# A change to a kernel

A Trainium2 kernel in raw Bass. Each change is traced through the code before it is run; then its result is given, and at the end why.

## The inputs

From the reference program:

~~~python
D_MODEL = 2048
BATCH = 1
SEQ = 256
DEPTH = 2
HEAD_DIM = 128
MLA_HEADS = 4
MLA_Q_LORA = 512
MLA_KV_LORA = 256
MLA_NOPE = 128
MLA_ROPE = 64
MLA_V = 128
FOX_HEADS = 4
NSA_HEADS = 8
NSA_KV_GROUPS = 2
NSA_GQA = NSA_HEADS // NSA_KV_GROUPS
NSA_CMP_LEN = 32
NSA_CMP_STRIDE = 16
NSA_CMP_HIDDEN = 512
NSA_SLC_BLOCK = 64
NSA_TOPK = 16
NSA_WINDOW = 512
NSA_SLC_Q_BLOCK = 64
W_MLA = MLA_HEADS * MLA_V
W_FOX = FOX_HEADS * HEAD_DIM
W_NSA = NSA_HEADS * HEAD_DIM
D_MIX = W_MLA + W_FOX + W_NSA
NSA_KV = NSA_KV_GROUPS * HEAD_DIM
IN_SPLITS = (MLA_Q_LORA, MLA_KV_LORA, MLA_ROPE,
             W_FOX, W_FOX, W_FOX, FOX_HEADS,
             W_NSA, NSA_KV, NSA_KV, NSA_KV, NSA_KV, NSA_KV, NSA_KV, 3 * NSA_HEADS)
IN_COLS = sum(IN_SPLITS)
Q_BLOCK = 128
ROPE_THETA = 500000.0
PARTIAL_ROT = HEAD_DIM // 4
D_FF = 4 * D_MODEL
MAX_POS_OFFSET = 1024
EPS = 1e-6
NEG = -1e30
BIG = 1e30
kernel_name = 'hybrid_mla_fox_nsa_block'
f32 = jnp.float32
~~~

The reference program's inputs, by name, type and shape:

~~~text
x: float32 [1, 256, 2048]
c: float32 [1, 2048]
positions: int32 [1, 256]
ada_w: float32 [2, 2048, 12288]
ada_b: float32 [2, 12288]
norm_mix: float32 [2, 2048]
norm_mlp: float32 [2, 2048]
w_in: float32 [2, 2048, 4956]
fox_b_f: float32 [2, 4]
mla_q_norm: float32 [2, 512]
mla_w_uq: float32 [2, 512, 768]
mla_kv_norm: float32 [2, 256]
mla_w_ukv: float32 [2, 256, 1024]
nsa_pos_k: float32 [2, 32, 128]
nsa_pos_v: float32 [2, 32, 128]
nsa_cmp_k_w1: float32 [2, 4096, 512]
nsa_cmp_k_w2: float32 [2, 512, 128]
nsa_cmp_v_w1: float32 [2, 4096, 512]
nsa_cmp_v_w2: float32 [2, 512, 128]
out_norm: float32 [2, 2048]
w_out: float32 [2, 2048, 2048]
mlp_w1: float32 [2, 2048, 8192]
mlp_w2: float32 [2, 8192, 2048]
final_norm: float32 [2048]
~~~

## The kernel

This version passes the check below. Parts that the changes do not touch are left out, as marked.

~~~python
import numpy as np
from contextlib import ExitStack
import concourse.bass as bass
from concourse import mybir
F32 = mybir.dt.float32
F32R = mybir.dt.float32r
I32 = mybir.dt.int32
ALU = mybir.AluOpType
ACT = mybir.ActivationFunctionType
AX = mybir.AxisListType
P = 128
D = 2048
SEQ = 256
LAYERS = 2
KT = D // P
# ... lines 16 to 19 left out
MLA_SCALE = (128 + 64) ** -0.5
HEAD_SCALE = 128 ** -0.5
THETA = 500000.0
# ... lines 23 to 48 stand in the diff
FRONT = sum(NPIECES)
SUPERS = 4
MLP_CHUNKS = 8
SUPER = MLP_CHUNKS * 8
PIECES = FRONT + SUPERS * SUPER
RING = 4
PCHUNKS = (len(CHUNKS) + SUPERS * MLP_CHUNKS) // 2
assert FRONT % RING == 0 and SUPER % RING == 0 and len(CHUNKS) % 2 == 0
ADA_N = 1024
# ... lines 58 to 67 stand in the diff
STEPS_SIDE = {}
def pe_at(q, step):
    STEPS_PE.setdefault(q, []).append(step)
def side_at(q, step):
    STEPS_SIDE.setdefault(q, []).append(step)
# ... lines 73 to 118 stand in the diff
N1_PIECES["n1_0"], N1_PIECES["n1_1"] = [], list(range(4))
N1T = [f"n1_{k}" for k in range(8)]
N2T = [f"n2_{k}" for k in range(8)]
T_NAMES = N1T + [s[1] for q in range(FRONT) for s in STEPS_PE.get(q, []) if s[0] == "T"] + N2T
T_NO = {n: i for i, n in enumerate(T_NAMES)}
T_FRONT = len(T_NAMES)
T_SUPER = 9
# ... lines 126 to 133 stand in the diff
Y_LAST_T = {"nqa": "nqa1", "fq": "fq1", "fk": "fk1", "cq": "cq1", "ckv": "kr", "nqb": "nqb1", "uq0": "uq0r",
            "kc": "kcT", "uq1": "uq1r", "vc": "ks", "kv0": "k0", "vs": "kw", "kv1": "k1"}
for j in range(4):
# ... lines 137 to 142 left out
SPLIT_NAMES = [n for n in T_NAMES if n[:2] in ("n1", "n2") or n in
               ("cq0", "cq1", "ckv0", "kcT", "vcT", "ofox0", "ofox1", "omla0", "omla1",
                "onsa0", "onsa1", "onsa2", "onsa3")]
SPLIT_NO = {n: i for i, n in enumerate(SPLIT_NAMES)}
SPLIT_FRONT = len(SPLIT_NAMES)
SPLIT_LAYER = SPLIT_FRONT + SUPERS * 8
# ... lines 149 to 153 left out
DVE_PROLOGUE, DVE_FRONT, DVE_SUPER = 30, 260, 20
def trunk(nc, x, c, positions, inv_freq, ada_w, ada_b, norm_mix, norm_mlp, w_in, fox_b_f, mla_q_norm, mla_w_uq,
          mla_kv_norm, mla_w_ukv, nsa_pos_k, nsa_pos_v, cmp_k_w1, cmp_k_w2, cmp_v_w1, cmp_v_w2,
          out_norm, w_out, mlp_w1, mlp_w2, final_norm, out):
    with ExitStack() as ctx:
        def sb(name, shape, dt=F32):
            return ctx.enter_context(nc.sbuf_tensor(name, shape, dt))
        def sem(name):
            return ctx.enter_context(nc.semaphore(name))
        X = sb("X", [P, 2, D])
        hT_hi, hT_lo = sb("hT_hi", [P, KT, SEQ], F32R), sb("hT_lo", [P, KT, SEQ], F32R)
        uT_hi, uT_lo = sb("uT_hi", [P, KT, SEQ], F32R), sb("uT_lo", [P, KT, SEQ], F32R)
        w_raw = sb("w_raw", [P, RING, 2, 512])
        w_hi, w_lo = sb("w_hi", [P, RING, 2, 512], F32R), sb("w_lo", [P, RING, 2, 512], F32R)
        ada_raw = sb("ada_raw", [P, 2, ADA_N])
        ada_acc = sb("ada_acc", [P, ADA_N])
        ybuf = sb("ybuf", [P, 2, 2, 512])
        arena = sb("arena", [P, 12544])
        ident, ones, tri, causal = sb("ident", [P, P]), sb("ones", [P, P]), sb("tri", [P, P]), sb("causal", [P, P])
        gcols = sb("gcols", [P, LAYERS * GAINS + KT])
        bcols = sb("bcols", [P, LAYERS, 96])
        posT = sb("posT", [P, LAYERS, 2, 32])
        g = sb("g", [P, GAINS])
        ada_A = sb("ada_A", [P, 32])
        ada_B = sb("ada_B", [P, 64])
        mscale = sb("mscale", [P, KT])
        silu_c = sb("silu_c", [P, KT])
        bcur = sb("bcur", [P, 64])
# ... lines 182 to 187 stand in the diff
        Rsel = sb("Rsel", [32, P])
        I2 = sb("I2", [64, 32])
        bmask = sb("bmask", [P, 8])
# ... lines 191 to 200 left out
        cmx, csum = small[:, 112:128], small[:, 128:144]
        def area(at, n):
            return arena[:, at:at + n]
# ... lines 204 to 213 stand in the diff
        MK = area(4864, 1024).rearrange("p (h t) -> p h t", h=4)
        MV = area(5888, 1024).rearrange("p (m n) -> p m n", m=2)
        NQ = area(6912, 2048).rearrange("p (h t) -> p h t", h=8)
# ... lines 217 to 233 stand in the diff
        FNB = area(6912, 2048)
        O_FOX = area(0, 1024).rearrange("p (h m n) -> p h m n", h=4, m=2)
        O_MLA = area(3072, 1024).rearrange("p (h m n) -> p h m n", h=4, m=2)
        uflat_hi = uT_hi[:, :, :].rearrange("p k t -> p (k t)")
        uflat_lo = uT_lo[:, :, :].rearrange("p k t -> p (k t)")
# ... lines 239 to 244 stand in the diff
        bank_O = ctx.enter_context(nc.psum_tensor("bank_O", [P, 2, SEQ], F32))
        bank_T = ctx.enter_context(nc.psum_tensor("bank_T", [P, 2, SEQ], F32))
        T512 = bank_T[:, :, :].rearrange("p a t -> p (a t)")
        loaded = sem("loaded")
        packed = sem("packed")
        consts = sem("consts")
        raw_landed = [sem(f"raw_landed{i}") for i in range(RING)]
# ... lines 252 to 257 stand in the diff
        v_hi, split_done = sem("v_hi"), sem("split_done")
        x_landed, out_ready = sem("x_landed"), sem("out_ready")
        sumsq, meansq, rstd_done = sem("sumsq"), sem("meansq"), sem("rstd_done")
        rms_src = sem("rms_src")
        s_scores, s_max, s_exp = sem("s_scores"), sem("s_max"), sem("s_exp")
        s_pt, s_ptev, s_pv, s_oev = sem("s_pt"), sem("s_ptev"), sem("s_pv"), sem("s_oev")
        fz, fe, fl = sem("fz"), sem("fe"), sem("fl")
# ... lines 265 to 282 left out
        ada_dram = ada_w.rearrange("l k n -> (l k) n")
        x_dram = x.rearrange("a (m p) d -> p (a m) d", p=P)
        out_dram = out.rearrange("a (m p) d -> p (a m) d", p=P)
        def layer_t(l, n):
            return l * T_LAYER + T_PROLOGUE + n + 1
# ... lines 288 to 293 left out
        def v_half(n, t):
            return ybuf[:, n % 2, :, 256 * t:256 * t + 256]
        block = ctx.enter_context(nc.Block())
        @block.sync
        def _(sp):
# ... lines 299 to 308 left out
            sp.dma_start(rows[o:o + KT, 0, :], c[0].rearrange("(k p) -> k p", p=P)).then_inc(packed, 16)
# ... lines 310 to 312 left out
            sp.dma_start(rope_b[:, 32:64], inv_freq.broadcast_to([P, 32])).then_inc(loaded, 16)
            sp.dma_start(fbias[:, :, :].rearrange("p l h -> p (l h)"),
                         fox_b_f.rearrange("(a l) h -> a (l h)", a=1).broadcast_to([P, LAYERS * 4])).then_inc(loaded, 16)
# ... lines 316 to 327 stand in the diff
                    start = sp.snap(row * width)
                    src = weights.rearrange("k n -> (k n)")[bass.ds(start, nk * P * width)]
                    src = src.rearrange("(k n) -> k n", n=width)[:, col:col + n]
                else:
                    row, col = sp.snap(row), sp.snap(col)
                    src = weights[bass.ds(row, nk * P), bass.ds(col, n)]
                sp.wait_ge(lo_done, at + q + 1)
                sp.dma_start(w_raw[:, q % RING, 0:nk, 0:n], src.rearrange("(k p) n -> p k n", p=P)
                             ).then_inc(raw_landed[q % RING], 16)
            with sp.Fori(0, LAYERS) as l:
                for i, (name, w, c0, n, kts, per) in enumerate(CHUNKS):
                    for p in range(NPIECES[i]):
                        q = FIRST[i] + p
                        if w == "cw1":
# ... lines 342 to 355 stand in the diff
                with sp.Fori(0, SUPERS) as s:
                    for ch in range(MLP_CHUNKS):
                        for p in range(8):
                            q = ch * 8 + p
                            at = l * PIECES + FRONT + s * SUPER
# ... lines 361 to 373 left out
        def _(pool):
            n = 0
            gp = nc.gpsimd
            def link(ins):
                nonlocal n
                n += 1
                ins.then_inc(pool_own, 1)
                pool.wait_ge(pool_own, n)
            def select(out_, fill, base, pattern, mult, op=ALU.is_ge):
                link(gp.affine_select(out=out_, in_=out_, compare_op=op, fill=fill, base=base, pattern=pattern,
# ... lines 384 to 389 stand in the diff
            select(tri[:], 0.0, 0, [[1, P]], -1)
            link(gp.memset(causal[:], 0.0))
# ... lines 392 to 594 left out
        def _(dve):
            v = nc.vector
            own = [0, 0]
            def link(ins):
                own[0] += 1
                ins.then_inc(dve_own, 1)
                dve.wait_ge(dve_own, own[1] + own[0])
            def region(base, count):
                own[0], own[1] = 0, base
                return count
            def close(count):
                assert own[0] <= count, own
                if count > own[0]:
                    dve.sem_inc(dve_own, count - own[0])
            def bc(ap, axis, n):
                ap = ap.unsqueeze(axis)
                shape = list(ap.shape)
                shape[axis] = n
# ... lines 613 to 619 stand in the diff
                dve.wait_ge(t_full, 2 + l)
                v.tensor_copy(bcols[:, l, :], T512[:, 0:96]).then_inc(t_free, 1)
            dve.wait_ge(t_full, 4)
            v.tensor_copy(posT[:].rearrange("p l k s -> p (l k s)"), T512[:, 0:P]).then_inc(t_free, 1)
# ... lines 624 to 641 left out
            for target, quarter in ((cos, 0.25), (sin, 0.0)):
# ... lines 643 to 651 left out
                lim = float(np.float32(3.1415925))
                last = v.tensor_scalar(target[:], target[:], lim, -lim, ALU.min, ALU.max)
# ... lines 654 to 681 stand in the diff
                v.tensor_tensor(w_lo[:, q % RING, 0:nk, 0:n], w_raw[:, q % RING, 0:nk, 0:n],
                                w_hi[:, q % RING, 0:nk, 0:n].bitcast(F32), ALU.subtract).then_inc(lo_done, 1)
# ... lines 684 to 715 left out
            def evac(l, name):
# ... lines 717 to 770 left out
                elif name == "kc":
                    v.tensor_copy(y[:, :, 0:384], a_[:, :, 0:384]).then_inc(done, 1)
                    dve.wait_ge(done, l * PCHUNKS + i // 2 + 2)
                    rope_heads(y, 0, 3).then_inc(y_full, 1)
                elif name == "vc":
                    v.tensor_copy(y[:, :, :], a_[:, :, :]).then_inc(done, 1)
                    dve.wait_ge(done, l * PCHUNKS + i // 2 + 2)
# ... lines 778 to 783 stand in the diff
                        last = v.tensor_copy(MV[:, m, 256 * j:256 * j + 256].rearrange("p (h d) -> p h d", h=2),
                                             src[:, :, 128:256])
                    last.then_inc(y_full, 1)
                    dve.wait_ge(y_full, y_value(l, name))
                    dve.sem_inc(done, 1)
# ... lines 789 to 793 left out
                elif name == "vw":
                    v.tensor_copy(VW, a_[:, :, 0:256])
                    v.tensor_copy(gates.rearrange("p m h r -> p m (h r)"), a_[:, :, 256:280]).then_inc(done, 1)
                    dve.wait_ge(done, l * PCHUNKS + i // 2 + 2)
                    dve.sem_inc(gate_in, 1)
                    dve.wait_ge(gate_e, l + 1)
# ... lines 800 to 806 stand in the diff
                tmp = ybuf[:, 0]
                link(v.tensor_tensor(tmp[:, :, :], a_[:, :, :], bc(gate[:, 512 * j:512 * j + 512], 1, 2), ALU.mult))
                xs = X[:, :, 512 * j:512 * j + 512]
                v.tensor_tensor(xs, xs, tmp[:, :, :], ALU.add).then_inc(done, 1)
# ... lines 811 to 827 left out
            def t_out(l, name):
# ... lines 829 to 852 left out
                elif name in ("ofox0", "ofox1", "omla0", "omla1") or name.startswith("onsa"):
                    j = int(name[-1])
                    k0 = {"ofox": 4, "omla": 0, "onsa": 8}[name[:4]] + 2 * j
# ... lines 856 to 858 left out
                elif name.startswith("n1_") or name.startswith("n2_"):
                    k = int(name[3:])
                    if k % 2 == 0 and k + 2 < 8:
                        fill_norm(l, name[:2], k // 2 + 1)
                    sh = ada_A[:, 2 * k:2 * k + 2] if name[1] == "1" else ada_B[:, 16 + 2 * k:18 + 2 * k]
# ... lines 864 to 875 stand in the diff
                    v.tensor_copy(hx, T512[:, 0:128]).then_inc(t_free, 1)
                    dve.wait_ge(t_free, layer_t(l, T_NO[name]))
                    link(v.tensor_tensor(ht, hx, hx, ALU.mult))
                    link(v.tensor_scalar(ht, ht, 0.044715, 1.0, ALU.mult, ALU.add))
                    v.tensor_tensor(ht, ht, hx, ALU.mult).then_inc(gelu_in, 1)
# ... lines 881 to 942 left out
            def slot(l, s):
                e = SLOTS[s - 2] if s >= 2 else None
                if e is not None:
                    kind, h = UNITS[e]
# ... lines 947 to 949 left out
                        link(v.tensor_tensor(fac, fac, gates[:, :, h, 1 if kind == "slc" else 2], ALU.mult))
                    o = {"fox": O_FOX, "mla": O_MLA, "slc": ONSA, "win": ONSA}[kind]
                    for m in range(2):
                        if kind == "win":
                            ins = v.scalar_tensor_tensor(o[:, h, m, :], bank_O[:, m, 0:128], fac[:, m:m + 1],
                                                         o[:, h, m, :], ALU.mult, ALU.add)
# ... lines 956 to 962 stand in the diff
                    dve.wait_ge(s_scores, l * NU + u + 1)
                    link(v.tensor_tensor(bank_S[:, 0:3:2, :], bank_S[:, 0:3:2, :], bc(causal[:], 1, 2), ALU.add))
# ... lines 965 to 967 left out
            def side_piece(l, q):
                i = CHUNK_OF[q]
                lo(l * PIECES, q, CHUNKS[i][5], CHUNKS[i][3])
                for kind, what in STEPS_SIDE.get(q, []):
# ... lines 972 to 976 left out
                        norm_o(l, what)
                    elif kind == "evac":
# ... lines 979 to 990 stand in the diff
                v.tensor_copy(g_fb, fbias[:].rearrange("p l h -> p (l h)")[:, bass.ds(l * 4, 4)])
                v.tensor_copy(pos_l[:].rearrange("p k s -> p (k s)"),
# ... lines 993 to 1007 left out
                dve.wait_ge(acc_free[1], l * PCHUNKS + len(CHUNKS) // 2 + 1)
                dve.sem_inc(rms_src, 1)
                mean_square(l, "n2", D)
                fill_norm(l, "n2", 0)
# ... lines 1012 to 1049 stand in the diff
            for m in range(2):
                ins = v.scalar_tensor_tensor(X[:, m, :], X[:, m, :], rstd[:, m:m + 1], FNB, ALU.mult, ALU.mult)
            ins.then_inc(out_ready, 1)
        @block.tensor
        def _(pe):
            pe.sem_inc(piece_used, RING)
# ... lines 1056 to 1059 left out
            for n, rows in enumerate((LAYERS * GAINS + KT, 96, 96, P)):
                if n:
                    pe.wait_ge(t_free, n)
                pe.transpose(T512[:, 0:rows], diag[0:rows, n, 0:P], ident[0:rows, 0:rows]).then_inc(t_full, 1)
            def t_begin(t):
# ... lines 1065 to 1071 stand in the diff
            with pe.Fori(0, SUPERS) as b:
                ada_sum(b + PACKS, b * KT + KT)
            def product(a_, at, q, p, n, per, st_hi, st_lo, k0, first, last):
                pe.wait_ge(lo_done, at + q + 1 + RING)
                for k in range(per):
                    wh, wl = w_hi[:, q % RING, k, 0:n], w_lo[:, q % RING, k, 0:n]
                    kt = k0 + k
                    for m in range(2):
                        tok = slice(P * m, P * m + P)
                        o = a_[:, m, 0:n]
                        pe.matmul(o, st_hi[:, kt, tok], wh, start=first and k == 0, stop=False)
                        pe.matmul(o, st_lo[:, kt, tok], wh, start=False, stop=False)
                        mm = pe.matmul(o, st_hi[:, kt, tok], wl, start=False, stop=last and k == per - 1)
                mm.then_inc(piece_used, 1)
# ... lines 1086 to 1096 left out
            Y_SOURCE = {"nqa0": ("nqa", (0, 128)), "nqa1": ("nqa", (256,)), "fq0": ("fq", (0, 128)),
# ... lines 1098 to 1104 left out
            def t_in(l, name):
# ... lines 1106 to 1161 left out
                elif name == "cpt":
                    t_begin(t)
                    pe.wait_ge(cmp_p, l + 1)
                    for m in range(2):
                        mm = pe.transpose(T512[:, P * m:P * m + P], cs[:, P * m:P * m + P], ident[:])
# ... lines 1167 to 1172 left out
                else:
                    n = GATE_ROWS.index(name)
                    t_begin(t)
                    pe.wait_ge(diag_done, 8 * l + n + 1)
                    pe.matmul(T512, ones[:], diag[:, 2 + n % 2, :], start=True, stop=True).then_inc(t_full, 1)
            def scores(l, u):
# ... lines 1179 to 1188 stand in the diff
                    o = bank_S[:, 0, :] if m == 0 else bank_S[:, 1:3, :].rearrange("p a t -> p (a t)")
                    if kind == "fox":
# ... lines 1191 to 1197 stand in the diff
                        mm = pe.matmul(o, MQR[r:r + 64, h // 2, qt], MKR[r:r + 64, 0:keys], start=False, stop=True)
                    else:
                        k_ = KS if kind == "slc" else KW
                        mm = pe.matmul(o, NQ[:, h, qt], k_[:, h // 4, 0:keys], start=True, stop=True)
                mm.then_inc(s_scores, 1)
            def probs_t(l, u):
                pe.wait_ge(s_exp, l * NU + u + 1)
                if u:
                    pe.wait_ge(s_ptev, l * NU + u)
                for k in range(3):
                    mm = pe.transpose(bank_PT[:, k, :], Pb[:, u % 2, P * k:P * k + P], ident[:])
                mm.then_inc(s_pt, 1)
            def values(l, u):
                kind, h = UNITS[u]
# ... lines 1212 to 1221 stand in the diff
                pe.matmul(bank_O[:, 0, 0:P], pt[:, 0:P], v0, start=True, stop=True)
                pe.matmul(bank_O[:, 1, 0:P], pt[:, P:2 * P], v0, start=True, stop=False)
                pe.matmul(bank_O[:, 1, 0:P], pt[:, 2 * P:3 * P], v1, start=False, stop=True).then_inc(s_pv, 1)
            def slot(l, s):
# ... lines 1226 to 1230 left out
                    probs_t(l, SLOTS[s - 1])
            with pe.Fori(0, LAYERS) as l:
                t_in(l, "n1_0")
# ... lines 1234 to 1240 stand in the diff
                            if p + 1 < 8:
                                t_in(l, f"n1_{p + 1}")
                            pe.wait_ge(split_done, splits + SPLIT_NO[f"n1_{p}"])
                        if name == "uq0" and p == 0:
# ... lines 1245 to 1252 stand in the diff
                                pe.wait_ge(split_done, splits + SPLIT_NO[("kcT", "vcT")[j]])
                            pe.wait_ge(lo_done, l * PIECES + q + 1 + RING)
                            for k in range(2):
                                kt = (p % 16) * 2 + k
                                st = BLK[j][:, 64 * kt:64 * kt + P]
                                pe.matmul(a_[:, j, :], st, w_hi[:, q % RING, k, :], start=kt == 0, stop=False)
                                mm = pe.matmul(a_[:, j, :], st, w_lo[:, q % RING, k, :], start=False, stop=kt == 31)
                            mm.then_inc(piece_used, 1)
# ... lines 1261 to 1268 stand in the diff
                            else:
                                slot(l, what)
                for name in N2T:
                    t_in(l, name)
                with pe.Fori(0, SUPERS) as s:
                    at = l * PIECES + FRONT + s * SUPER
                    t0 = l * T_LAYER + T_PROLOGUE + T_FRONT + s * T_SUPER
                    for ch in range(MLP_CHUNKS):
                        a_ = acc[ch % 2]
# ... lines 1278 to 1298 left out
def kernel(**inputs):
# ... lines 1300 to 1304 left out
    for name in _INS:
        a = freq if name == "inv_freq" else np.ascontiguousarray(inputs[name])
        arrays[f"in_{name}"] = a
        args.append(nc.dram_tensor(f"in_{name}", a.shape, mybir.dt.from_np(a.dtype), kind="ExternalInput").ap())
    args.append(nc.dram_tensor("result", (1, SEQ, D), F32, kind="ExternalOutput").ap())
# ... lines 1310 to 1312 left out
~~~

## The check

Each version is built for the chip and then run in the instruction-level simulator with its race detector on. The run must end, and the outputs must be finite and agree with the reference within bounds. A version can fail by a data race, a semaphore race, a deadlock, NaN or inf, wrong values, a read of memory that it has not written, or a refusal by the build. The simulator fills memory that was never written with NaN and refuses most reads of bytes that still belong to an earlier tile.

## Change 1, to the kernel above

~~~diff
--- before.py
+++ after.py
@@ -23,26 +23,33 @@
 TWO_PI = 2 * np.pi
 CHUNKS = [
     ("nqa", "w_in", 2368, 388, 16, 2),
-    ("fq", "w_in", 832, 512, 16, 2),
-    ("fk", "w_in", 1344, 512, 16, 2),
-    ("fv", "w_in", 1856, 512, 16, 2),
+    ("nqb", "w_in", 2756, 512, 16, 2),
+    ("kc", "w_in", 3268, 384, 16, 2),
+    ("vc", "w_in", 3652, 512, 16, 2),
+    ("vs", "w_in", 4164, 512, 16, 2),
+    ("vw", "w_in", 4676, 280, 16, 2),
     ("cq", "w_in", 0, 512, 16, 2),
     ("ckv", "w_in", 512, 320, 16, 2),
-    ("nqb", "w_in", 2756, 512, 16, 2),
+    ("fq", "w_in", 832, 512, 16, 2),
     ("uq0", "uq", 0, 384, 4, 2),
-    ("kc", "w_in", 3268, 384, 16, 2),
+    ("fk", "w_in", 1344, 512, 16, 2),
     ("uq1", "uq", 384, 384, 4, 2),
-    ("vc", "w_in", 3652, 512, 16, 2),
+    ("fv", "w_in", 1856, 512, 16, 2),
     ("kv0", "ukv", 0, 512, 2, 1),
-    ("vs", "w_in", 4164, 512, 16, 2),
     ("kv1", "ukv", 512, 512, 2, 1),
-    ("vw", "w_in", 4676, 280, 16, 2),
     ("cw1", "cw1", 0, 512, 64, 2),
-    ("wo0", "w_out", 0, 512, 16, 2),
-    ("wo1", "w_out", 512, 512, 16, 2),
+    ("wo0a", "w_out", 0, 512, 8, 2),
+    ("wo1a", "w_out", 512, 512, 8, 2),
+    ("wo0b", "w_out", 0, 512, 8, 2),
+    ("wo1b", "w_out", 512, 512, 8, 2),
     ("wo2", "w_out", 1024, 512, 16, 2),
     ("wo3", "w_out", 1536, 512, 16, 2),
 ]
+OUT_ROWS = [4, 6, 0, 2, 8, 10, 12, 14]
+def block_of(name, w, p, per):
+    if w == "w_out":
+        return OUT_ROWS[p + (4 if name in ("wo0b", "wo1b") else 0)]
+    return p * per
 CI = {c[0]: i for i, c in enumerate(CHUNKS)}
 NPIECES = [c[4] // c[5] for c in CHUNKS]
 FIRST = [sum(NPIECES[:i]) for i in range(len(CHUNKS))]
@@ -58,10 +65,13 @@
 ADA_FRONT = 8 * KT
 ADA_LAYER = ADA_FRONT + SUPERS * KT
 assert ADA_FRONT <= FRONT
-UNITS = [("fox", h) for h in range(4)] + [("mla", h) for h in range(4)] + \
-        [("slc", h) for h in range(8)] + [("win", h) for h in range(8)]
+ADA_FIRST = SUPERS * KT
+FIRST_RING = 8
+UNITS = [("slc", h) for h in range(8)] + [("win", h) for h in range(8)] + \
+        [("fox", h) for h in range(4)] + [("mla", h) for h in range(4)]
 NU = len(UNITS)
-SLOTS = [0, 1, 2, 3, None, None] + list(range(4, NU)) + [None, None]
+SLOTS = list(range(16)) + [None, None] + list(range(16, NU)) + [None, None]
+LAST_NSA, LAST_FOX, LAST_MLA = 15, 19, 23
 def piece(name, p):
     return FIRST[CI[name]] + p
 STEPS_PE = {}
@@ -73,46 +83,56 @@
 def t_step(q, name, lag=2):
     pe_at(q, ("T", name))
     side_at(q + lag, ("T", name))
-for host, done in (("fq", "nqa"), ("fk", "fq"), ("fv", "fk"), ("cq", "fv"), ("ckv", "cq"), ("nqb", "ckv"),
-                   ("uq0", "nqb"), ("kc", "uq0"), ("uq1", "kc"), ("vc", "uq1"), ("kv0", "vc"), ("vs", "kv0"),
-                   ("kv1", "vs"), ("vw", "kv1"), ("cw1", "vw"), ("wo1", "wo0"), ("wo2", "wo1"), ("wo3", "wo2")):
+for host, done in (("nqb", "nqa"), ("kc", "nqb"), ("vc", "kc"), ("vs", "vc"), ("vw", "vs"), ("cq", "vw"), ("ckv", "cq"),
+                   ("fq", "ckv"), ("uq0", "fq"), ("fk", "uq0"), ("uq1", "fk"), ("fv", "uq1"), ("kv0", "fv"),
+                   ("kv1", "kv0"), ("cw1", "kv1"), ("wo1b", "wo0b"), ("wo2", "wo1b"), ("wo3", "wo2")):
     side_at(piece(host, 1), ("evac", done))
-for q, name in ((piece("fq", 2), "nqa0"), (piece("fq", 4), "nqa1"), (piece("fq", 6), "cum"),
-                (piece("fk", 2), "fq0"), (piece("fk", 4), "fq1"), (piece("fv", 2), "fk0"), (piece("fv", 4), "fk1"),
-                (piece("ckv", 3), "cq0"), (piece("ckv", 5), "cq1"), (piece("nqb", 3), "ckv0"),
-                (piece("nqb", 5), "kr"), (piece("kc", 0), "nqb0"), (piece("kc", 2), "nqb1"),
-                (piece("kc", 4), "uq0n"), (piece("kc", 6), "uq0r"), (piece("vc", 0), "nq7"),
-                (piece("vc", 2), "kcT"), (piece("vc", 4), "uq1n"), (piece("vc", 6), "uq1r"),
-                (piece("vs", 0), "vcT"), (piece("vs", 2), "ks"), (piece("vs", 4), "k0"),
-                (piece("vw", 0), "kw"), (piece("vw", 2), "k1"),
-                (piece("cw1", 5), "ofox0"), (piece("cw1", 7), "ofox1"),
-                (piece("cw1", 11), "omla0"), (piece("cw1", 13), "omla1"),
-                (piece("cw1", 18), "hid0"), (piece("cw1", 21), "kcmp"), (piece("cw1", 23), "csc"),
-                (piece("cw1", 26), "cpt")):
+for q, name in ((piece("nqb", 2), "nqa0"), (piece("nqb", 4), "nqa1"), (piece("nqb", 6), "cum"),
+                (piece("kc", 2), "nqb0"), (piece("kc", 4), "nqb1"), (piece("vc", 2), "nq7"), (piece("vc", 4), "kcT"),
+                (piece("vs", 2), "vcT"), (piece("vs", 4), "ks"), (piece("vw", 2), "kw"),
+                (piece("ckv", 3), "cq0"), (piece("ckv", 5), "cq1"), (piece("fq", 3), "ckv0"), (piece("fq", 5), "kr"),
+                (piece("fk", 0), "fq0"), (piece("fk", 2), "fq1"), (piece("fk", 4), "uq0n"), (piece("fk", 6), "uq0r"),
+                (piece("fv", 0), "fk0"), (piece("fv", 2), "fk1"), (piece("fv", 4), "uq1n"), (piece("fv", 6), "uq1r"),
+                (piece("cw1", 0), "k0"), (piece("cw1", 2), "k1"),
+                (piece("cw1", 20), "ofox0"), (piece("cw1", 22), "ofox1"), (piece("cw1", 24), "hid0"),
+                (piece("cw1", 26), "kcmp"), (piece("cw1", 28), "csc"), (piece("cw1", 30), "cpt")):
     t_step(q, name)
-side_at(piece("cw1", 3), ("rms", "ofox"))
-side_at(piece("cw1", 9), ("rms", "omla"))
+side_at(piece("cw1", 18), ("rms", "ofox"))
 side_at(piece("cw1", 17), ("hpre", 0))
+for s, q in enumerate([piece("vw", 3) + (14 * k) // 5 for k in range(18)]
+                      + [piece("cw1", 0) + 3 * k for k in range(10)]):
+    lag = 2 if s < 18 else 3
+    pe_at(q, ("slot", s))
+    side_at(q + lag, ("slot", s))
+assert len(SLOTS) == 28
+W = piece("wo0a", 0)
+side_at(W, ("rms", "omla"))
+t_step(W, "omla0", lag=1)
+t_step(W, "omla1", lag=1)
+side_at(W + 1, ("hpre", 1))
+for q, name in ((W + 2, "hid1"), (W + 3, "vcmp"), (W + 4, "vrep"), (W + 4, "co0"), (W + 4, "co1"), (W + 5, "co2"),
+                (W + 5, "co3")):
+    t_step(q, name, lag=1)
+side_at(W + 6, ("rms", "onsa"))
+for name in ("onsa0", "onsa1", "onsa2", "onsa3"):
+    t_step(W + 7, name, lag=1)
+side_at(W + 8, ("diag", 0))
+side_at(W + 8, ("diag", 1))
+for j in range(4):
+    t_step(W + 9 + j, f"gta{j}")
+    t_step(W + 14 + 2 * j, f"gtm{j}")
+ADA_AT = []
+for q in range(FRONT):
+    c = CHUNKS[sum(q >= f for f in FIRST) - 1]
+    if len(ADA_AT) < ADA_FRONT and not (c[1] == "cw1" and (q - FIRST[CI["cw1"]]) % 3 == 2) and c[1] != "ukv":
+        if ADA_AT and len(ADA_AT) % KT == 0 and q < ADA_AT[-1] + 2:
+            continue
+        ADA_AT.append(q)
+assert len(ADA_AT) == ADA_FRONT and ADA_AT[-1] + 2 < FRONT
+ADA_NO = {q: n for n, q in enumerate(ADA_AT)}
+ADA_BLOCKS = [0, 1, 6, 7, 2, 3, 4, 5]
 for b in range(8):
-    t_step(16 * b + 14, f"ada{b}")
-for s, q in enumerate([piece("ckv", 0), piece("ckv", 2), piece("ckv", 4), piece("ckv", 6), piece("nqb", 0),
-                       piece("nqb", 2), piece("vw", 4), piece("vw", 6)]
-                      + [piece("cw1", 0) + (3 * k) // 2 for k in range(20)]):
-    pe_at(q, ("slot", s))
-    side_at(q + 2, ("slot", s))
-assert len(SLOTS) == 28
-W = piece("wo0", 0)
-side_at(W + 1, ("hpre", 1))
-for name in ("hid1", "vcmp", "vrep", "co0", "co1", "co2", "co3"):
-    t_step(W + 3, name)
-side_at(W + 5, ("rms", "onsa"))
-for name in ("onsa0", "onsa1", "onsa2", "onsa3"):
-    t_step(W + 3, name)
-side_at(W + 5, ("diag", 0))
-side_at(W + 5, ("diag", 1))
-for j in range(4):
-    t_step(W + 4 + j, f"gta{j}", lag=3)
-    t_step(W + 10 + 2 * j, f"gtm{j}")
+    t_step(ADA_AT[KT * b + KT - 1], f"ada{b}")
 GATE_ROWS = [f"gta{j}" for j in range(4)] + [f"gtm{j}" for j in range(4)]
 CHUNK_OF = [i for i in range(len(CHUNKS)) for p in range(NPIECES[i])]
 N1_PIECES = {f"n1_{k}": [k + 2] for k in range(2, 8)}
@@ -126,8 +146,8 @@
 T_LAYER = T_FRONT + SUPERS * T_SUPER
 T_PROLOGUE = 4 + 4
 PACKS = 4
-Y_NAMES = [f"n1y{j}" for j in range(4)] + ["nqa", "fq", "fk", "cq", "ckv", "nqb", "uq0", "kc", "uq1", "vc",
-                                           "kv0", "vs", "kv1"] + [f"n2y{j}" for j in range(4)]
+Y_NAMES = [f"n1y{j}" for j in range(4)] + ["nqa", "nqb", "kc", "vc", "vs", "cq", "ckv", "fq", "uq0",
+                                           "fk", "uq1", "kv0", "kv1"] + [f"n2y{j}" for j in range(4)]
 Y_NO = {n: i for i, n in enumerate(Y_NAMES)}
 Y_FRONT = len(Y_NAMES)
 Y_LAYER = Y_FRONT + SUPERS * 4
@@ -182,6 +202,8 @@
         pos_l = sb("pos_l", [P, 2, 32])
         cos, sin = sb("cos", [P, 2, 32]), sb("sin", [P, 2, 32])
         rope_a, rope_b = sb("rope_a", [P, P]), sb("rope_b", [P, P])
+        cum = sb("cum", [4, SEQ])
+        nident = sb("nident", [4, 4])
         fbias = sb("fbias", [P, LAYERS, 4])
         cmask = sb("cmask", [P, 2, 16])
         any_ok = sb("any_ok", [P, 2])
@@ -204,10 +226,10 @@
         FQ = area(0, 1024).rearrange("p (h t) -> p h t", h=4)
         FK = area(1024, 1024).rearrange("p (h t) -> p h t", h=4)
         FV = area(2048, 1024).rearrange("p (m n) -> p m n", m=2)
-        KS = area(1024, 512).rearrange("p (g t) -> p g t", g=2)
-        KW = area(1536, 512).rearrange("p (g t) -> p g t", g=2)
-        VS = area(2048, 512).rearrange("p (m n) -> p m n", m=2)
-        VW = area(2560, 512).rearrange("p (m n) -> p m n", m=2)
+        KS = area(4864, 512).rearrange("p (g t) -> p g t", g=2)
+        KW = area(5376, 512).rearrange("p (g t) -> p g t", g=2)
+        VS = area(5888, 512).rearrange("p (m n) -> p m n", m=2)
+        VW = area(6400, 512).rearrange("p (m n) -> p m n", m=2)
         MQ = area(3072, 1024).rearrange("p (h t) -> p h t", h=4)
         MQR = area(4096, 512).rearrange("p (a t) -> p a t", a=2)
         MKR = area(4608, 256)
@@ -217,17 +239,16 @@
         ONSA = area(8960, 2048).rearrange("p (h m n) -> p h m n", h=8, m=2)
         Pb = area(11008, 768).rearrange("p (u n) -> p u n", u=2)
         PTb = area(11776, 768).rearrange("p (u n) -> p u n", u=2)
-        cum, ncum = arena[0:4, 4864:5120], arena[0:4, 5120:5376]
-        junk = area(8960, 1024)
+        junk = area(0, 1024)
         blk = area(8960, 1024).rearrange("p (l r) -> p l r", l=32)
-        hpre = arena[0:64, 4096:4608]
+        hpre = arena[0:64, 1024:1536]
         hid = area(0, 128).rearrange("p (j r) -> p j r", j=4)
         hx, ht = area(128, 128), area(256, 128)
         cs = area(384, 256)
         cpt = area(640, 256).rearrange("p (m q) -> p m q", m=2)
         kcmp = area(896, 32)
-        vcmp = arena[0:32, 3072:3200]
-        cw2 = [area(5888, 512).rearrange("p (j n) -> p j n", j=4), area(6400, 512).rearrange("p (j n) -> p j n", j=4)]
+        vcmp = arena[0:32, 4096:4224]
+        cw2 = [area(2048, 512).rearrange("p (j n) -> p j n", j=4), area(2560, 512).rearrange("p (j n) -> p j n", j=4)]
         VBD = area(4864, 1024).rearrange("p (h n) -> p h n", h=8)
         GTA = area(6912, 2048)
         GTM = area(1024, 2048)
@@ -239,6 +260,7 @@
         BLK = [uflat_hi[:, 1536:1536 + 33 * 64], uflat_lo[:, 1536:1536 + 33 * 64]]
         diag = ybuf[:, :, :, :].rearrange("p b m n -> p (b m) n")
         junk_y = ybuf[:, :, :, :].rearrange("p b m n -> p (b m n)")
+        first_raw = area(0, FIRST_RING * ADA_N).rearrange("p (r n) -> p r n", r=FIRST_RING)
         acc = [ctx.enter_context(nc.psum_tensor(f"acc{i}", [P, 2, 512], F32)) for i in range(2)]
         bank_S = ctx.enter_context(nc.psum_tensor("bank_S", [P, 4, P], F32))
         bank_PT = ctx.enter_context(nc.psum_tensor("bank_PT", [P, 4, P], F32))
@@ -252,6 +274,7 @@
         hi_done, lo_done, piece_used = sem("hi_done"), sem("lo_done"), sem("piece_used")
         acc_free = [sem("acc_free0"), sem("acc_free1")]
         ada_landed = [sem("ada_landed0"), sem("ada_landed1")]
+        first_landed = [sem(f"first_landed{i}") for i in range(FIRST_RING)]
         ada_used = sem("ada_used")
         t_full, t_free = sem("t_full"), sem("t_free")
         y_full = sem("y_full")
@@ -316,12 +339,15 @@
             sp.dma_start(X[:, :, :], x_dram).then_inc(x_landed, 16)
             def ada_tile(at, first_row, col, n):
                 row, col = sp.snap(first_row), sp.snap(col)
-                sp.wait_ge(ada_used, at + n + 1)
+                sp.wait_ge(ada_used, at + n + FIRST_RING - 1)
                 sp.dma_start(ada_raw[:, n % 2, :], ada_dram[bass.ds(row, P), bass.ds(col, ADA_N)]
                              ).then_inc(ada_landed[n % 2], 16)
             with sp.Fori(0, SUPERS) as b:
                 for kt in range(KT):
-                    ada_tile(b * KT, kt * P, b * ADA_N, kt)
+                    col = sp.snap(b * ADA_N)
+                    sp.wait_ge(ada_used, b * KT + kt + 1)
+                    sp.dma_start(first_raw[:, kt % FIRST_RING, :], ada_dram[kt * P:kt * P + P, bass.ds(col, ADA_N)]
+                                 ).then_inc(first_landed[kt % FIRST_RING], 16)
             def put(at, q, weights, row, nk, col, n):
                 if type(col) is int:
                     width = weights.shape[1]
@@ -342,14 +368,15 @@
                             put(l * PIECES, q, cw1_dram[p // 16], l * 4096 + (p % 16) * 256, 2, 0, 512)
                         else:
                             weights, k = w_dram[w]
-                            row = (l + 1) * k + (p * per * P - k) if name == "cq" else l * k + p * per * P
+                            block_row = block_of(name, w, p, per) * P
+                            row = (l + 1) * k + (block_row - k) if name == "cq" else l * k + block_row
                             put(l * PIECES, q, weights, row, per, c0, n)
-                        n_ada = q - 2
-                        if 0 <= n_ada < ADA_FRONT:
-                            ada_tile(l * ADA_LAYER + SUPERS * KT, l * D + (n_ada % KT) * P, 4096 + (n_ada // KT) * ADA_N,
-                                     n_ada)
-                        if q == piece("cw1", 18):
-                            sp.wait_ge(s_oev, l * NU + 8)
+                        if q - 1 in ADA_NO:
+                            n_ada = ADA_NO[q - 1]
+                            ada_tile(l * ADA_LAYER + SUPERS * KT, l * D + (n_ada % KT) * P,
+                                     4096 + ADA_BLOCKS[n_ada // KT] * ADA_N, n_ada)
+                        if q == piece("cw1", 24):
+                            sp.wait_ge(s_oev, l * NU + LAST_FOX + 1)
                             for j in range(2):
                                 sp.dma_start(cw2[j], cw2_dram[j][bass.ds(l * 512, 512), :]
                                              .rearrange("(k p) n -> p k n", p=P)).then_inc(cw2_landed, 16)
@@ -384,6 +411,8 @@
                                       channel_multiplier=mult))
             link(gp.memset(ident[:], 0.0))
             select(ident[:], 1.0, 0, [[-1, P]], 1, ALU.not_equal)
+            link(gp.memset(nident[:], 0.0))
+            select(nident[:], -1.0, 0, [[-1, 4]], 1, ALU.not_equal)
             link(gp.memset(ones[:], 1.0))
             link(gp.memset(mhalf, -0.5))
             link(gp.memset(tri[:], 1.0))
@@ -613,7 +642,7 @@
                 return ap.broadcast_to(shape)
             count = region(0, DVE_PROLOGUE)
             dve.sem_inc(lo_done, RING)
-            dve.sem_inc(ada_used, 2)
+            dve.sem_inc(ada_used, FIRST_RING)
             dve.wait_ge(t_full, 1)
             v.tensor_copy(gcols[:], T512[:, 0:LAYERS * GAINS + KT]).then_inc(t_free, 1)
             for l in range(LAYERS):
@@ -654,28 +683,27 @@
                 if quarter:
                     link(last)
             last.then_inc(ang_ready, 1)
-            def ada_tile(n, first, landed):
-                kt = n % KT
-                dve.wait_ge(ada_landed[n % 2], landed)
-                raw = ada_raw[:, n % 2, :]
+            def ada_tile(kt, raw, tiles):
                 if kt == 0:
                     ins = v.tensor_scalar(ada_acc[:], raw, silu_c[:, 0:1], None, ALU.mult)
                 else:
-                    dve.wait_ge(ada_used, first + 2)
+                    dve.wait_ge(ada_used, tiles + FIRST_RING)
                     ins = v.scalar_tensor_tensor(ada_acc[:], raw, silu_c[:, kt:kt + 1], ada_acc[:], ALU.mult, ALU.add)
                 ins.then_inc(ada_used, 1)
             def ada_out(dst, bias, t_value):
                 dve.wait_ge(t_full, t_value)
                 v.tensor_tensor(dst, T512[:, 0:8], bias, ALU.add).then_inc(t_free, 1)
+            dve.wait_ge(x_landed, 16)
+            dve.sem_inc(rms_src, 1)
             with dve.Fori(0, SUPERS) as b:
                 for kt in range(KT):
                     if kt == 0:
                         dve.wait_ge(t_full, b + PACKS)
-                    ada_tile(kt, b * KT + kt, 16 * (b * (KT // 2) + kt // 2 + 1))
+                    dve.wait_ge(first_landed[kt % FIRST_RING], 16 * (b * (KT // FIRST_RING) + kt // FIRST_RING + 1))
+                    ada_tile(kt, first_raw[:, kt % FIRST_RING, :], b * KT + kt)
                 cols = bass.ds(dve.snap(b * 8), 8)
                 ada_out(ada_A[:, cols], bcols[:, 0, cols], b + PACKS + 1)
             close(count)
-            dve.wait_ge(x_landed, 16)
             dve.wait_ge(trig_done, 1)
             def lo(at, q, nk, n):
                 dve.wait_ge(hi_done, at + q + 1)
@@ -778,6 +806,8 @@
                     rope_heads(y, 256, 2).then_inc(y_full, 1)
                 elif name in ("kv0", "kv1"):
                     j = int(name[-1])
+                    if j == 0:
+                        dve.wait_ge(s_pv, l * NU + LAST_NSA + 1)
                     for m in range(2):
                         src = a_[:, m, :].rearrange("p (h d) -> p h d", h=2)
                         v.tensor_copy(y[:, m, 0:256].rearrange("p (h d) -> p h d", h=2), src[:, :, 0:128])
@@ -800,7 +830,7 @@
                     link(v.tensor_scalar_add(gates, gates, 1.0))
                     link(v.reciprocal(gates, gates))
                 elif name.startswith("wo"):
-                    j = int(name[-1])
+                    j = int(name[2])
                     dve.wait_ge(t_free, layer_t(l, T_NO["gta3"]))
                     residual(a_, GTA, j, done)
             def residual(a_, gate, j, done):
@@ -864,12 +894,11 @@
                     split(l, name, v_half(Y_NO[name[:2] + "y0"] + k // 2, k % 2), mscale[:, 2 * k:2 * k + 2], sh,
                           hT_lo[:, 2 * k:2 * k + 2, :], hT_hi[:, 2 * k:2 * k + 2, :])
                 elif name.startswith("ada"):
-                    b = int(name[3:])
+                    b = ADA_BLOCKS[int(name[3:])]
                     ada_out(ada_B[:, 8 * b:8 * b + 8], bcur[:, 8 * b:8 * b + 8], layer_t(l, T_NO[name]))
                 elif name == "cum":
                     dve.wait_ge(t_full, layer_t(l, T_NO[name]))
-                    v.tensor_copy(cum, bank_T[0:4, 0, :])
-                    v.tensor_scalar(ncum, bank_T[0:4, 0, :], -1.0, None, ALU.mult).then_inc(t_free, 1)
+                    v.tensor_copy(cum[:], bank_T[0:4, 0, :]).then_inc(t_free, 1)
                 elif name in ("hid0", "hid1"):
                     j = int(name[-1])
                     dve.wait_ge(t_full, layer_t(l, T_NO[name]))
@@ -956,7 +985,7 @@
                         else:
                             ins = v.tensor_scalar(o[:, h, m, :], bank_O[:, m, 0:128], fac[:, m:m + 1], None, ALU.mult)
                     ins.then_inc(s_oev, 1)
-                    if e in (3, 7, NU - 1):
+                    if e in (LAST_NSA, LAST_FOX, LAST_MLA):
                         dve.wait_ge(s_oev, l * NU + e + 1)
                 u = SLOTS[s]
                 if u is not None:
@@ -979,12 +1008,42 @@
                         evac(l, what)
                     elif kind == "diag":
                         diagonals(l, what)
-                if q < ADA_FRONT:
-                    if q % KT == 0 and q:
-                        dve.wait_ge(t_full, layer_t(l, T_NO[f"ada{q // KT - 1}"]))
-                    tiles = l * ADA_LAYER + SUPERS * KT + q
-                    ada_tile(q, tiles, 16 * (l * (ADA_LAYER // 2) + (SUPERS * KT + q) // 2 + 1))
-            dve.sem_inc(rms_src, 1)
+                if q in ADA_NO:
+                    n = ADA_NO[q]
+                    dve.wait_ge(ada_landed[n % 2], 16 * (l * (ADA_LAYER // 2) + n // 2 + 1))
+                    ada_tile(n % KT, ada_raw[:, n % 2, :], l * ADA_LAYER + ADA_FIRST + n)
+            def mlp_piece(l, s, q):
+                lo(l * PIECES + FRONT + s * SUPER, q, 2, 512)
+                if q % 4 == 1:
+                    n = q // 4
+                    dve.wait_ge(ada_landed[n % 2], 16 * (l * (ADA_LAYER // 2) + s * (KT // 2) + (ADA_FRONT + n) // 2 + 1))
+                    ada_tile(n % KT, ada_raw[:, n % 2, :], l * ADA_LAYER + ADA_FIRST + ADA_FRONT + s * KT + n)
+            def mlp_part(l, s, end):
+                count = region(l * (DVE_FRONT + SUPERS * DVE_SUPER) + DVE_PROLOGUE + DVE_FRONT + s * DVE_SUPER,
+                               DVE_SUPER)
+                at = l * PIECES + FRONT + s * SUPER
+                for q in range(2, end):
+                    if q == SUPER - 1:
+                        cols, bias_cols = dve.snap(s * 8), dve.snap(l * -96 + s * 8 + 96)
+                        ada_out(ada_A[:, bass.ds(cols, 8)],
+                                bcols[:].rearrange("p l n -> p (l n)")[:, bass.ds(bias_cols, 8)],
+                                l * T_LAYER + T_PROLOGUE + T_FRONT + (s + 1) * T_SUPER)
+                    mlp_piece(l, s, q)
+                    j, p = q // 8 - 1, q % 8
+                    if 0 <= j < 4 and p in (3, 5):
+                        t = (p - 3) // 2
+                        kt = 4 * j + 2 * t
+                        splits = l * SPLIT_LAYER + SPLIT_FRONT + s * 8 + 2 * j + t
+                        dve.wait_ge(v_hi, splits + 1)
+                        v.tensor_tensor(uT_lo[:, kt:kt + 2, :], v_half(j, t), uT_hi[:, kt:kt + 2, :].bitcast(F32),
+                                        ALU.subtract).then_inc(split_done, 1)
+                    if 4 <= j and p == 1:
+                        dve.wait_ge(piece_used, at + 8 * (j + 1) + RING)
+                        residual(acc[j % 2], GTM, j - 4, acc_free[j % 2])
+                if end == SUPER:
+                    dve.wait_ge(piece_used, at + SUPER + RING)
+                    residual(acc[1], GTM, 3, acc_free[1])
+                close(count)
             with dve.Fori(0, LAYERS) as l:
                 count = region(l * (DVE_FRONT + SUPERS * DVE_SUPER) + DVE_PROLOGUE, DVE_FRONT)
                 v.tensor_copy(g[:], gcols[:, bass.ds(l * GAINS, GAINS)])
@@ -1012,38 +1071,12 @@
                 for n in N2T:
                     t_out(l, n)
                 close(count)
-                with dve.Fori(0, SUPERS) as s:
-                    count = region(l * (DVE_FRONT + SUPERS * DVE_SUPER) + DVE_PROLOGUE + DVE_FRONT + s * DVE_SUPER,
-                                   DVE_SUPER)
-                    at = l * PIECES + FRONT + s * SUPER
-                    t0 = l * T_LAYER + T_PROLOGUE + T_FRONT + s * T_SUPER
-                    for ch in range(MLP_CHUNKS):
-                        for p in range(8):
-                            q = ch * 8 + p
-                            lo(at, q, 2, 512)
-                            if q % 4 == 1:
-                                n = q // 4
-                                tiles = l * ADA_LAYER + SUPERS * KT + ADA_FRONT + s * KT + n
-                                ada_tile(n, tiles, 16 * (l * (ADA_LAYER // 2) + s * (KT // 2)
-                                                               + (SUPERS * KT + ADA_FRONT + n) // 2 + 1))
-                            j = ch - 1
-                            if 0 <= j < 4 and p in (3, 5):
-                                t = (p - 3) // 2
-                                kt = 4 * j + 2 * t
-                                splits = l * SPLIT_LAYER + SPLIT_FRONT + s * 8 + 2 * j + t
-                                dve.wait_ge(v_hi, splits + 1)
-                                v.tensor_tensor(uT_lo[:, kt:kt + 2, :], v_half(j, t), uT_hi[:, kt:kt + 2, :].bitcast(F32),
-                                                ALU.subtract).then_inc(split_done, 1)
-                            if 4 <= j and p == 1:
-                                dve.wait_ge(piece_used, at + 8 * ch + RING)
-                                residual(acc[j % 2], GTM, j - 4, acc_free[j % 2])
-                    cols, bias_cols = dve.snap(s * 8), dve.snap(l * -96 + s * 8 + 96)
-                    ada_out(ada_A[:, bass.ds(cols, 8)],
-                            bcols[:].rearrange("p l n -> p (l n)")[:, bass.ds(bias_cols, 8)], t0 + T_SUPER)
-                    dve.wait_ge(piece_used, at + SUPER + RING)
-                    residual(acc[1], GTM, 3, acc_free[1])
-                    dve.wait_ge(acc_free[1], l * PCHUNKS + len(CHUNKS) // 2 + s * 4 + 5)
-                    close(count)
+                mlp_piece(l, 0, 0)
+                mlp_piece(l, 0, 1)
+                with dve.Fori(0, SUPERS - 1) as s:
+                    mlp_part(l, s, SUPER + 2)
+                mlp_part(l, SUPERS - 1, SUPER)
+                dve.wait_ge(acc_free[1], l * PCHUNKS + len(CHUNKS) // 2 + SUPERS * 4 + 1)
                 dve.sem_inc(rms_src, 1)
             mean_square(LAYERS, "final", D)
             dve.wait_ge(fn_landed, 16)
@@ -1065,7 +1098,7 @@
                 pe.wait_ge(t_free, t)
             def ada_sum(t, tiles):
                 t_begin(t)
-                pe.wait_ge(ada_used, tiles + 2)
+                pe.wait_ge(ada_used, tiles + FIRST_RING)
                 for k in range(8):
                     mm = pe.matmul(T512[:, k:k + 1], ada_acc[:, P * k:P * k + P], ones[:, 0:1], start=True, stop=True)
                 mm.then_inc(t_full, 1)
@@ -1179,10 +1212,8 @@
                 kind, h = UNITS[u]
                 if u:
                     pe.wait_ge(s_exp, l * NU + u)
-                if u == 0:
-                    pe.wait_ge(t_free, layer_t(l, T_NO["fk1"]))
-                elif u == 4:
-                    pe.wait_ge(t_free, layer_t(l, T_NO["k1"]))
+                if UNITS[u][1] == 0:
+                    pe.wait_ge(t_free, layer_t(l, T_NO[{"slc": "ks", "win": "kw", "fox": "fk1", "mla": "k1"}[kind]]))
                 for m in range(2):
                     qt = slice(P * m, P * m + P)
                     keys = P * (m + 1)
@@ -1191,7 +1222,7 @@
                         pe.matmul(o, FQ[:, h, qt], FK[:, h, 0:keys], start=True, stop=False)
                         onehot = ident[0:4, h:h + 1]
                         pe.matmul(o, cum[:, qt], onehot.broadcast_to([4, keys]), start=False, stop=False)
-                        mm = pe.matmul(o, onehot.broadcast_to([4, P]), ncum[:, 0:keys], start=False, stop=True)
+                        mm = pe.matmul(o, nident[:, h:h + 1].broadcast_to([4, P]), cum[:, 0:keys], start=False, stop=True)
                     elif kind == "mla":
                         r = 64 * (h % 2)
                         pe.matmul(o, MQ[:, h, qt], MK[:, h, 0:keys], start=True, stop=False)
@@ -1212,10 +1243,9 @@
                 pe.wait_ge(s_ptev, l * NU + u + 1)
                 if u:
                     pe.wait_ge(s_oev, l * NU + u)
-                if u == 0:
-                    pe.wait_ge(acc_free[CI["fv"] % 2], l * PCHUNKS + CI["fv"] // 2 + 2)
-                elif UNITS[u] == ("win", 0):
-                    pe.wait_ge(acc_free[CI["vw"] % 2], l * PCHUNKS + CI["vw"] // 2 + 2)
+                if h == 0 and kind != "mla":
+                    i = CI[{"slc": "vs", "win": "vw", "fox": "fv"}[kind]]
+                    pe.wait_ge(acc_free[i % 2], l * PCHUNKS + i // 2 + 2)
                 V, c0 = {"fox": (FV, P * h), "mla": (MV, P * h), "slc": (VS, P * (h // 4)), "win": (VW, P * (h // 4))}[kind]
                 v0, v1 = V[:, 0, c0:c0 + P], V[:, 1, c0:c0 + P]
                 pt = PTb[:, u % 2, :]
@@ -1234,7 +1264,10 @@
                 for i, (name, w, c0, n, kts, per) in enumerate(CHUNKS):
                     a_ = acc[i % 2]
                     splits = l * SPLIT_LAYER + 1
-                    pe.wait_ge(acc_free[i % 2], l * PCHUNKS + i // 2 + 1)
+                    if name in ("wo0b", "wo1b"):
+                        pe.sem_inc(acc_free[i % 2], 1)
+                    else:
+                        pe.wait_ge(acc_free[i % 2], l * PCHUNKS + i // 2 + 1)
                     for p in range(NPIECES[i]):
                         q = FIRST[i] + p
                         if name == "nqa":
@@ -1245,8 +1278,10 @@
                             pe.wait_ge(split_done, splits + SPLIT_NO["cq1"])
                         if name == "kv0" and p == 0:
                             pe.wait_ge(split_done, splits + SPLIT_NO["ckv0"])
-                        if name == "wo0" and p in (0, 4):
-                            pe.wait_ge(split_done, splits + SPLIT_NO["omla1" if p == 0 else "onsa3"])
+                        if name == "wo0a" and p in (0, 2):
+                            pe.wait_ge(split_done, splits + SPLIT_NO["omla1" if p else "ofox1"])
+                        if name == "wo0b" and p == 0:
+                            pe.wait_ge(split_done, splits + SPLIT_NO["onsa3"])
                         if name == "cw1":
                             j = p // 16
                             if p % 16 == 0:
@@ -1261,8 +1296,8 @@
                         else:
                             st, k0 = {"w_in": ((hT_hi, hT_lo), 0), "w_out": ((hT_hi, hT_lo), 0), "uq": ((uT_hi, uT_lo), 0),
                                       "ukv": ((uT_hi, uT_lo), 4)}[w]
-                            product(a_, l * PIECES, q, p, n, per, st[0], st[1], k0 + p * per, p == 0,
-                                    p == NPIECES[i] - 1)
+                            product(a_, l * PIECES, q, p, n, per, st[0], st[1], k0 + block_of(name, w, p, per),
+                                    p == 0 and name not in ("wo0b", "wo1b"), p == NPIECES[i] - 1 and name not in ("wo0a", "wo1a"))
                         for kind, what in STEPS_PE.get(q, []):
                             if kind == "T":
                                 t_in(l, what)
~~~

### Trace

1. The hunks, in order.
 - CHUNKS/OUT_ROWS: new chunk order; `wo0` and `wo1` split into a/b halves; row permutation.
 - UNITS/SLOTS: nsa first, then fox, then mla; `LAST_*`, `FIRST_RING`.
 - Step tables: evac, T, slot, rms, diag and ada placements.
 - Y_NAMES: ybuf order. `cum` leaves the arena; `nident` added; `ncum` dropped.
 - Arena: KS/KW/VS/VW onto MK/MV; junk to 0, hpre to 1024, vcmp to 4096, cw2 to 2048.
 - `first_raw` ring of 8 with `first_landed`; `ada_used` offsets.
 - SP: `block_of`, ada issue, cw2 wait on `s_oev`.
 - DVE: early `rms_src`; kv0 waits `s_pv`; cum copy; MLP loop rotated by two pieces.
 - PE: unit waits, `acc_free` self-increment, product start/stop flags.

2. Piece numbers. Starts: nqa 0, nqb 8, kc 16, vc 24, vs 32, vw 40, cq 48, ckv 56, fq 64, uq0 72, fk 74, uq1 82, fv 84, kv0 92, kv1 94, cw1 96, wo0a 128, wo1a 132, wo0b 136, wo1b 140, wo2 144, wo3 152. FRONT is 160, divisible by 4. There are 22 chunks, so PCHUNKS is 27.

3. `acc_free`: can the split output chunks miscount? wo0a is chunk 16 and waits for 9 on bank pair 0 (relative to the layer). No evac belongs to it; at wo0b `pe.sem_inc(acc_free[i % 2], 1)` makes 10. wo2 (chunk 20) waits for 11, reached by `evac wo0b`. wo1a, wo1b and wo3 count the same way. wo0a starts its group at p == 0 and wo0b continues without start; the halves of the other column block lie in the other acc tensor, so its `first_mm` clears another bank. Closed.

4. KS/KW/VS/VW against MK/MV. `evac kv0` is at side piece 95 and has `dve.wait_ge(s_pv, l * NU + LAST_NSA + 1)`, 16 values. Slot 17 holds values of unit 15, at PE piece 43 + (14*17)//5 = 90. PE reaches 90 without DVE's piece 95. The wait is met, and it also covers MK, written by k0 after it. Closed.

5. ybuf order: kv0 (15) reuses fk's slot (13); fk1 transposes at 86, evac at 95. kv1 (16) reuses uq1's; uq1r at 90, evac at 97. fk (13) over fq (11): fq1 at 76, evac at 83. Closed.

6. gta3 has its PE step at W+12 = 140, side 142, while `evac wo0b` at 141 waits `t_free` for gta3. Deadlock? Before the change gta3 had its side step at W+10 and `evac wo0` stood at W+9, with the same wait. If DVE freed gta3, that version could not run; so another engine frees it, and its piece 142 needs from the ring only piece 138 used, which DVE at 141 does not block. Closed on that inference; the freeing lines are left out.

7. Early `rms_src`: DVE has waited `t_full` up to 4 before the increment, so PE has finished reading the packed rows in ybuf. The square pass that may use `junk_y` follows them. `x_landed` is issued by SP ahead of the ada tiles. Closed as far as printed.

8. hpre at 1024 lies on FK. `hpre 0` is at side cw1+17. The last fox scores are slot 21, PE cw1+9; DVE's slot 21 at cw1+12 waits for those scores. Closed. cw2 at 2048 lies on FV; SP waits `s_oev` for 20, incremented when fox head 3 has been evacuated. Closed provided that DVE gets there.

9. Now the fox slots themselves. `[piece("cw1", 0) + 3 * k for k in range(10)]` are slots 18 to 27, with `lag = 3`. Slot 18 (unit 16, fox 0): PE cw1+0, side cw1+3. Slot 21 (unit 19, fox 3): PE cw1+9. DVE's slot evacuates `e = SLOTS[s - 2]`, so unit 19 is written to O_FOX in slot 23: k = 5, PE cw1+15, side cw1+18.

10. The norm of that tensor: `side_at(piece("cw1", 18), ("rms", "ofox"))`. It is at the same piece, cw1+18 = 114. Which comes first? `side_at` appends, and `for kind, what in STEPS_SIDE.get(q, [])` runs in append order. The rms line stands above the slot loop, so the list at 114 holds rms ofox before slot 23. DVE therefore calls `norm_o(l, "ofox")` before it writes fox head 3.

11. What is read then? O_FOX is `area(0, 1024)`, head h at 256h, the same columns as FQ head h. At 114, heads 0 to 2 are outputs (slots 20, 21, 22 at cw1+9, +12, +15), but columns 768 to 1023 still hold FQ head 3: initialised, finite query values. The sum of squares for both token halves takes those in. The following evacuation `v.tensor_scalar(o[:, h, m, :], ...)` then writes head 3 after the norm step. If the scale is applied in place, head 3 goes un-normalised to ofox1; if it is applied later, all four heads carry a wrong rstd. Either way the values are wrong in both layers.

12. Does anything turn this into another failure? The body of norm_o is left out. A wait there on `s_oev` reaching 20 would hang DVE, since the increment is later on the same queue. The printed drain `if e in (LAST_NSA, LAST_FOX, LAST_MLA): dve.wait_ge(s_oev, ...)` sits inside slot, which suggests the norm itself relies on program order and does not wait. PE's ofox1 at cw1+22 waits `lo_done` of that piece, posted by DVE after 114, so that read is ordered. An engine still squaring while head 3 is written would be a race, but the DVE norm needs the mean square before it goes on.

13. Compare the others. omla: unit 23 is evacuated in slot 27, side cw1+30 = 126, rms at W = 128: in order. onsa: slc and win are evacuated by slot 17, side 92; co steps end at W+6 = 134, appended before the rms at W+6: in order. Only ofox is reversed.

14. MLP rotation: pieces 0 and 1 of super 0 run before the loop; each trip covers q = 2 to 65, where 64 and 65 are the next super's first two. `lo` at 65 uses at + 65, and ada n = 16 gives `n % KT` = 0, count s*16 + 16, equal to the next super's start. The last trip ends at 63. Closed. `first_raw` increments: tile kt+8 waits `ada_used` ≥ kt+1 + 8·0 with the prologue's 8 extra, that is kt+9, after tile kt is used. Closed. Growth from `cum` is about 1 KiB per partition, small.

15. Weighing: the certain fault is the ofox norm taken before fox head 3 exists, on every schedule, with finite old bytes in its place. Forecast: the run ends with wrong values. A hang, if the unseen norm waits on `s_oev`, or a race on O_FOX comes second.

Verdict before the run: it gives wrong values (chance of passing: 12 in 100).

### Result

The version deadlocked.

~~~text
DeadlockException: Deadlock detected!
simulate(): machine quiescent with 13 timeline(s) still parked — deadlock:
  Core 0: DVE waits for PE, PE waits for ACT, ACT waits for DVE.
  The program has branches, so an instruction said to be still to come may never run.
  Core 0: DVE is stuck at I-7975 (TensorTensor, kernel.py:921): t_full (Sem123) is 57 and must be >= 58. PE I-9429 (Matmult, kernel.py:1125) adds 1 on each pass of its loop, and PE is stuck in that loop at I-12099; 83 more instructions would add to it.
  Core 0: PE is stuck at I-12099 (Matmult, kernel.py:1186): t_free (Sem124) is 56 and must be >= 57. ACT I-3614 (Activation, kernel.py:466) adds 1 on each pass of its loop, and ACT is stuck in that loop at I-4683; 84 more instructions would add to it.
  Core 0: ACT is stuck at I-4683 (Activation, kernel.py:460): rms_src (Sem133) is 5 and must be >= 6. DVE I-6595 (EventSemaphore, just before kernel.py:729) adds 1 on each pass of its loop, and DVE is stu
~~~

## Trying a fix

In layer 0, DVE's `t_full` 58 is `T_NO` 49, `vrep`. PE's missing `t_free` 57 is the release of number 48, `ada6`. `ADA_AT` ends block 6 at piece 131, so `ada6` and `vrep` both get side piece 133, at lags 2 and 1. The ada loop appends last: DVE runs `vrep` first, PE cannot start it, and `ada_out` stands behind it. ACT's `rms_src` 6 is likely onsa's, a consequence; its last line is cut. The ada `t_step` line set this off. Side order must match PE order: lag 1 puts `ada6` after `vcmp` at 132. Lag 1 for every block would put `ada7` before `gtm3`. Step 10's reversed ofox norm, hidden from the final comparison, moves to 115, after slot 23.

~~~diff
--- before.py
+++ after.py
@@ -98,5 +98,5 @@
                 (piece("cw1", 26), "kcmp"), (piece("cw1", 28), "csc"), (piece("cw1", 30), "cpt")):
     t_step(q, name)
-side_at(piece("cw1", 18), ("rms", "ofox"))
+side_at(piece("cw1", 19), ("rms", "ofox"))
 side_at(piece("cw1", 17), ("hpre", 0))
 for s, q in enumerate([piece("vw", 3) + (14 * k) // 5 for k in range(18)]
@@ -133,5 +133,5 @@
 ADA_BLOCKS = [0, 1, 6, 7, 2, 3, 4, 5]
 for b in range(8):
-    t_step(ADA_AT[KT * b + KT - 1], f"ada{b}")
+    t_step(ADA_AT[KT * b + KT - 1], f"ada{b}", lag=1 if b == 6 else 2)
 GATE_ROWS = [f"gta{j}" for j in range(4)] + [f"gtm{j}" for j in range(4)]
 CHUNK_OF = [i for i in range(len(CHUNKS)) for p in range(NPIECES[i])]
~~~

At 132 DVE frees `vcmp`, then `ada6`; `vrep` follows at 133, before block 7 overwrites `ada_acc`. Every printed front step then has one order on PE and DVE. The ofox norm follows head 3 and precedes `ofox0` at 116. Counts and space stay. The later part has not run: the MLP's `ada_out` before piece 63 hangs if PE sums only after that piece, in left-out lines. A pass is somewhat more likely than not. Chance of passing: 66 in 100.

The patched version passed the check.

The run confirms that the front no longer hangs and that PE's ada sum, the forecast's guess at left-out lines, does not wait for piece 63. The patch cures the order and gives up only one piece of lag for `ada6`; the ofox move had no run alone, and no chip ran it. "Every printed front step then has one order" is false: DVE takes `ada5`, `ofox1` and `csc` (pieces 110, 120 and 126) before slots 22, 25 and 27, PE after. The printed slot lines use `bank_S`, `bank_PT` and `bank_O`, not `bank_T`, so `t_begin` does not tie those pairs. That DVE is the engine that frees `vcmp` rests on left-out lines.

## Why change 1 failed

Steps sharing `bank_T` pass one at a time: `t_begin` waits for the previous step's `t_free`, so DVE has to meet them in PE's order. `STEPS_SIDE` follows `q + lag`, then append order. Before the change the `ada` steps and those at `W + 3` all had lag 2, which kept the order. The cycle lies in each engine's program order, so a chip would hang too (not run there).

The trace in hindsight. No step compared the order of T steps on the two sides. Step 6 took only gta3. Step 13 ended "Only ofox is reversed" after comparing rms steps alone; it did not ask whether every `t_step` keeps PE order on the side. Printed and unchecked were the default `lag=2`, the `lag=1` calls at W to W+7, and the `ADA_AT` loop; listing pieces 131 to 133 for both engines would have shown it.

The forecast fault of steps 9 to 11, `rms ofox` ahead of slot 23 in piece 114, is in the printed code. Its wrong values were never seen: it raises no stop, and the hang at W+5 ends the simulation. The patched version moves that norm behind slot 23. Step 15's "the run ends with wrong values" was false: it ranked the fault first without considering that a later hang hides wrong values.

To carry over. When steps sharing one counted PSUM bank are scheduled on two engines with differing lags, list both engines' order by piece, including same-piece append order, and check that they agree. A hang then outranks an earlier wrong value, which is only compared after the run ends.
